# Software-pipelined emission order in the first modulation and standard-projection loop: second-half low-part subtract and its matmuls issued one trip later

A Trainium2 kernel in Tile, reviewed for correctness before it was run.

## The reference

~~~python
import jax, jax.numpy as jnp
from jax import lax
import numpy as np
D_MODEL = 1024
BATCH = 1
SEQ = 1024
DEPTH = 1
N_BRANCH = 4
MIX = D_MODEL // 4
ML_HEADS = 4
ML_DH = MIX // ML_HEADS
ML_CHUNK = 64
GLA_HEADS = 4
GLA_DH = MIX // GLA_HEADS
GLA_RANK = 16
GLA_TAU = 16.0
GLA_CHUNK = 16
CONF_WIDTH = 31
SC_WIDTH = 3
FFN_WIDTH = 3
FFN_HIDDEN = ((8 * D_MODEL // 3 + 255) // 256) * 256
EPS = 1e-6
IN_SPLITS = (
    ("ml_q", MIX), ("ml_k", MIX), ("ml_v", MIX), ("ml_o", MIX),
    ("ml_i", ML_HEADS), ("ml_f", ML_HEADS),
    ("gla_q", MIX), ("gla_k", MIX), ("gla_v", MIX), ("gla_r", MIX), ("gla_a", GLA_RANK),
    ("conf", 2 * MIX),
    ("sc", 3 * MIX),
    ("gate", N_BRANCH * D_MODEL),
)
IN_WIDTH = sum(w for _, w in IN_SPLITS)
kernel_name = "hybrid_gated_mlstm_gla_conformer_shortconv_block"
def rms_norm(x, g):
    xf = x.astype(jnp.float32)
    y = xf * lax.rsqrt(jnp.mean(xf * xf, axis=-1, keepdims=True) + EPS)
    return (y * g.astype(jnp.float32)).astype(x.dtype)
def layer_norm(x, g, b):
    xf = x.astype(jnp.float32)
    mu = jnp.mean(xf, axis=-1, keepdims=True)
    xc = xf - mu
    y = xc * lax.rsqrt(jnp.mean(xc * xc, axis=-1, keepdims=True) + EPS)
    return (y * g.astype(jnp.float32) + b.astype(jnp.float32)).astype(x.dtype)
def head_rms_norm(t, g, n_heads):
    Bn, S, H, d = t.shape
    tf = t.astype(jnp.float32)
    y = tf * lax.rsqrt(jnp.mean(tf * tf, axis=-1, keepdims=True) + EPS)
    y = y * g.astype(jnp.float32).reshape(n_heads, d)
    return y.reshape(Bn, S, H * d)
def causal_dwconv(x, w):
    K, C = w.shape
    return lax.conv_general_dilated(
        x, w[:, None, :].astype(x.dtype), window_strides=(1,), padding=[(K - 1, 0)],
        dimension_numbers=("NWC", "WIO", "NWC"), feature_group_count=C)
def split_columns(proj):
    out = {}
    off = 0
    for name, width in IN_SPLITS:
        out[name] = proj[..., off:off + width]
        off += width
    return out
def split_heads(t, n_heads):
    return t.reshape(t.shape[:2] + (n_heads, t.shape[-1] // n_heads))
def to_chunks(t, L):
    Bn, S, H = t.shape[:3]
    t = t.reshape((Bn, S // L, L, H) + t.shape[3:])
    return jnp.moveaxis(t, (1, 3), (0, 2))
def from_chunks(t):
    NC, Bn, H, L = t.shape[:4]
    t = jnp.moveaxis(t, (0, 2), (1, 3))
    return t.reshape((Bn, NC * L, H) + t.shape[4:])
def mlstm_chunked(q, k, v, i_pre, f_pre):
    f32 = jnp.float32
    Bn, S, H, Dk = q.shape
    Dv = v.shape[-1]
    L = ML_CHUNK
    xs = (to_chunks(q.astype(f32) * (Dk ** -0.5), L), to_chunks(k.astype(f32), L),
          to_chunks(v.astype(f32), L), to_chunks(i_pre.astype(f32), L),
          to_chunks(jax.nn.log_sigmoid(f_pre.astype(f32)), L))
    causal = jnp.tril(jnp.ones((L, L), dtype=bool))
    def step(carry, chunk):
        C, n, m = carry
        qc, kc, vc, ic, fc = chunk
        b = jnp.cumsum(fc, axis=-1)
        logD = jnp.where(causal, b[..., :, None] - b[..., None, :] + ic[..., None, :], -jnp.inf)
        g = b + m[..., None]
        mt = jnp.maximum(g, jnp.max(logD, axis=-1))
        w_inter = jnp.exp(g - mt)
        qk = jnp.einsum('bhtd,bhsd->bhts', qc, kc) * jnp.exp(logD - mt[..., None])
        num = (w_inter[..., None] * jnp.einsum('bhtd,bhde->bhte', qc, C)
               + jnp.einsum('bhts,bhse->bhte', qk, vc))
        den = w_inter * jnp.einsum('bhtd,bhd->bht', qc, n) + jnp.sum(qk, axis=-1)
        h = num / jnp.maximum(jnp.abs(den), jnp.exp(-mt))[..., None]
        bL = b[..., -1]
        a = bL[..., None] - b + ic
        m_new = jnp.maximum(bL + m, jnp.max(a, axis=-1))
        w = jnp.exp(a - m_new[..., None])
        decay = jnp.exp(bL + m - m_new)
        C = decay[..., None, None] * C + jnp.einsum('bhs,bhsd,bhse->bhde', w, kc, vc)
        n = decay[..., None] * n + jnp.einsum('bhs,bhsd->bhd', w, kc)
        return (C, n, m_new), h
    init = (jnp.zeros((Bn, H, Dk, Dv), f32), jnp.zeros((Bn, H, Dk), f32), jnp.zeros((Bn, H), f32))
    _, h = lax.scan(step, init, xs)
    return from_chunks(h)
def gla_chunked(q, k, v, log_a):
    f32 = jnp.float32
    Bn, S, H, Dk = q.shape
    Dv = v.shape[-1]
    L = GLA_CHUNK
    xs = (to_chunks(q.astype(f32) * (Dk ** -0.5), L), to_chunks(k.astype(f32), L),
          to_chunks(v.astype(f32), L), to_chunks(log_a.astype(f32), L))
    causal = jnp.tril(jnp.ones((L, L), dtype=bool))
    def step(state, chunk):
        qc, kc, vc, lac = chunk
        b = jnp.cumsum(lac, axis=2)
        bL = b[:, :, -1:, :]
        q_dec = qc * jnp.exp(b)
        attn = jnp.where(causal, jnp.einsum('bhtd,bhsd->bhts', q_dec, kc * jnp.exp(-b)), 0.0)
        o = jnp.einsum('bhtd,bhde->bhte', q_dec, state) + jnp.einsum('bhts,bhse->bhte', attn, vc)
        k_dec = kc * jnp.exp(bL - b)
        state = jnp.exp(bL[:, :, 0, :])[..., None] * state + jnp.einsum('bhsd,bhse->bhde', k_dec, vc)
        return state, o
    _, o = lax.scan(step, jnp.zeros((Bn, H, Dk, Dv), f32), xs)
    return from_chunks(o)
def token_mixer(h, w_in, ml_i_bias, ml_f_bias, ml_norm_g, w_ml_out, gla_w_a2, gla_a_bias,
                gla_norm_g, w_gla_out, conf_dw_w, conf_dw_b, conf_ln_g, conf_ln_b, w_conf_out,
                conf_out_b, sc_dw_w, w_sc_out, merge_gate_b, w_o):
    Bn, S, _ = h.shape
    p = split_columns(h @ w_in)
    ml = mlstm_chunked(split_heads(p["ml_q"], ML_HEADS), split_heads(p["ml_k"], ML_HEADS),
                       split_heads(p["ml_v"], ML_HEADS), p["ml_i"] + ml_i_bias, p["ml_f"] + ml_f_bias)
    ml = head_rms_norm(ml, ml_norm_g, ML_HEADS).astype(h.dtype)
    y_ml = (ml * jax.nn.sigmoid(p["ml_o"])) @ w_ml_out
    log_a = jax.nn.log_sigmoid((p["gla_a"] @ gla_w_a2 + gla_a_bias).astype(jnp.float32)) / GLA_TAU
    gl = gla_chunked(split_heads(p["gla_q"], GLA_HEADS), split_heads(p["gla_k"], GLA_HEADS),
                     split_heads(p["gla_v"], GLA_HEADS), split_heads(log_a, GLA_HEADS))
    gl = head_rms_norm(gl, gla_norm_g, GLA_HEADS).astype(h.dtype)
    y_gla = (gl * jax.nn.silu(p["gla_r"])) @ w_gla_out
    a, g = jnp.split(p["conf"], 2, axis=-1)
    u = causal_dwconv(a * jax.nn.sigmoid(g), conf_dw_w) + conf_dw_b
    u = jax.nn.silu(layer_norm(u, conf_ln_g, conf_ln_b))
    y_conf = u @ w_conf_out + conf_out_b
    bg, cg, xv = jnp.split(p["sc"], 3, axis=-1)
    y_sc = (bg * causal_dwconv(cg * xv, sc_dw_w)) @ w_sc_out
    gates = jax.nn.sigmoid(p["gate"] + merge_gate_b).reshape(Bn, S, N_BRANCH, D_MODEL)
    merged = (gates[:, :, 0] * y_ml + gates[:, :, 1] * y_gla
              + gates[:, :, 2] * y_conf + gates[:, :, 3] * y_sc)
    return merged @ w_o
def conv_ffn(h, w_up, dw_w, w_down):
    u = causal_dwconv(h @ w_up, dw_w)
    a, v = jnp.split(u, 2, axis=-1)
    return (jax.nn.silu(a) * v) @ w_down
def setup_inputs(seed: int = 0) -> dict:
    key = jax.random.key(seed)
    keys = list(jax.random.split(key, 40))
    def nrm(shape, scale):
        return jax.random.normal(keys.pop(), shape, jnp.float32) * scale
    L = DEPTH
    D = D_MODEL
    return {
        "x": nrm((BATCH, SEQ, D), 1.0),
        "c": nrm((BATCH, D), 1.0),
        "ada_w": nrm((L, D, 6 * D), 0.5 * D ** -0.5),
        "ada_b": nrm((L, 6 * D), 0.02),
        "tm_pre_g": 1.0 + nrm((L, D), 0.05),
        "tm_post_g": 1.0 + nrm((L, D), 0.05),
        "cm_pre_g": 1.0 + nrm((L, D), 0.05),
        "cm_post_g": 1.0 + nrm((L, D), 0.05),
        "w_in": nrm((L, D, IN_WIDTH), D ** -0.5),
        "ml_i_bias": nrm((L, ML_HEADS), 0.1),
        "ml_f_bias": 3.0 + nrm((L, ML_HEADS), 0.5),
        "ml_norm_g": 1.0 + nrm((L, MIX), 0.05),
        "w_ml_out": nrm((L, MIX, D), MIX ** -0.5),
        "gla_w_a2": nrm((L, GLA_RANK, MIX), GLA_RANK ** -0.5),
        "gla_a_bias": nrm((L, MIX), 0.1),
        "gla_norm_g": 1.0 + nrm((L, MIX), 0.05),
        "w_gla_out": nrm((L, MIX, D), MIX ** -0.5),
        "conf_dw_w": nrm((L, CONF_WIDTH, MIX), CONF_WIDTH ** -0.5),
        "conf_dw_b": nrm((L, MIX), 0.02),
        "conf_ln_g": 1.0 + nrm((L, MIX), 0.05),
        "conf_ln_b": nrm((L, MIX), 0.02),
        "w_conf_out": nrm((L, MIX, D), MIX ** -0.5),
        "conf_out_b": nrm((L, D), 0.02),
        "sc_dw_w": nrm((L, SC_WIDTH, MIX), SC_WIDTH ** -0.5),
        "w_sc_out": nrm((L, MIX, D), MIX ** -0.5),
        "merge_gate_b": nrm((L, N_BRANCH * D), 0.02),
        "w_o": nrm((L, D, D), D ** -0.5),
        "ffn_w_up": nrm((L, D, 2 * FFN_HIDDEN), D ** -0.5),
        "ffn_dw_w": nrm((L, FFN_WIDTH, 2 * FFN_HIDDEN), FFN_WIDTH ** -0.5),
        "ffn_w_down": nrm((L, FFN_HIDDEN, D), FFN_HIDDEN ** -0.5),
    }
def reference(x, c, ada_w, ada_b, tm_pre_g, tm_post_g, cm_pre_g, cm_post_g, w_in, ml_i_bias,
              ml_f_bias, ml_norm_g, w_ml_out, gla_w_a2, gla_a_bias, gla_norm_g, w_gla_out,
              conf_dw_w, conf_dw_b, conf_ln_g, conf_ln_b, w_conf_out, conf_out_b, sc_dw_w,
              w_sc_out, merge_gate_b, w_o, ffn_w_up, ffn_dw_w, ffn_w_down):
    c_act = jax.nn.silu(c)
    for l in range(DEPTH):
        mod = (c_act @ ada_w[l] + ada_b[l])[:, None, :]
        sh_t, sc_t, g_t, sh_c, sc_c, g_c = jnp.split(mod, 6, axis=-1)
        h = rms_norm(x, tm_pre_g[l]) * (1.0 + sc_t) + sh_t
        y = token_mixer(h, w_in[l], ml_i_bias[l], ml_f_bias[l], ml_norm_g[l], w_ml_out[l],
                        gla_w_a2[l], gla_a_bias[l], gla_norm_g[l], w_gla_out[l], conf_dw_w[l],
                        conf_dw_b[l], conf_ln_g[l], conf_ln_b[l], w_conf_out[l], conf_out_b[l],
                        sc_dw_w[l], w_sc_out[l], merge_gate_b[l], w_o[l])
        x = x + g_t * rms_norm(y, tm_post_g[l])
        h = rms_norm(x, cm_pre_g[l]) * (1.0 + sc_c) + sh_c
        y = conv_ffn(h, ffn_w_up[l], ffn_dw_w[l], ffn_w_down[l])
        x = x + g_c * rms_norm(y, cm_post_g[l])
    return x
_drawn_inputs = setup_inputs
def setup_inputs(seed=0):
    import zlib
    import numpy as np
    out = dict(_drawn_inputs(seed))
    spreads = {}
    factors = {'tm_post_g': 3.828,
     'cm_pre_g': 2.903,
     'cm_post_g': 3.894,
     'ml_i_bias': 64.0,
     'ml_norm_g': 8.0,
     'gla_a_bias': 8.0,
     'gla_norm_g': 8.0,
     'conf_dw_b': 8.0,
     'conf_ln_g': 8.0,
     'conf_ln_b': 40.845,
     'conf_out_b': 29.215,
     'merge_gate_b': 8.0}
    for name, (base, spread) in spreads.items():
        noise = np.random.default_rng([zlib.crc32(name.encode()), seed]).standard_normal(out[name].shape)
        drawn = base * np.exp(spread * noise) if base else spread * noise
        out[name] = __import__('jax').numpy.asarray(drawn.astype(out[name].dtype))
    for name, factor in factors.items():
        out[name] = (out[name] * factor).astype(out[name].dtype)
    return out
~~~

## The kernel before

This version passed the check below.

Parts that the change does not touch are left out, as marked.

~~~python
from contextlib import ExitStack
import numpy as np
import concourse.bass as bass
import concourse.tile as tile
from concourse import mybir
from concourse._compat import with_exitstack
F32 = mybir.dt.float32
F32R = mybir.dt.float32r
U32 = mybir.dt.uint32
AF = mybir.ActivationFunctionType
ALU = mybir.AluOpType
AX = mybir.AxisListType
P = 128
S = 1024
D = 1024
HS = 512
KT = D // P
NB = 4
MIX = 256
HEADS = 4
DH = 64
NCH = S // P
CONF_W = 31
EARLY = 16
EP = (3, 2, 2)
# ... lines 26 to 28 left out
FIN_POOL = ((0, 1, 2), (0, 2))
W3 = 4
NX = 4
W0 = 14
N_FIRST = 8
W_POOL = (3,)
ML_RATE = 1.3
C_RATE = 0.45
LE = 3
LN = (4, 5)
VL = 8
C_TURN = 9
C_RATE2 = 0.85
GLA_RATE = 2.0
IN_ORDER = {"P": "G", "G": "G", "E": "", "O": "", "F": "", "W": "T"}
POOL_LO = range(8)
FFN = 2816
NF = FFN // P
EPS = 1e-6
TAU = 16.0
OFF = dict(q=0, k=256, v=512, o=768, i=1024, f=1028, gq=1032, gk=1288, gv=1544, gr=1800, ga=2056,
           ca=2072, cg=2328, sb=2584, sc=2840, sx=3096, gate=3352)
PROJ = ["sc", "sx", "sb", "ca", "cg", "q", "k", "v", "o", "gq", "gk", "gv", "gr"]
TILE_OF = {"misc": 0}
for _n, _nm in enumerate(PROJ):
    TILE_OF[_nm] = 1 + 2 * _n
NPROJ = 1 + 2 * len(PROJ)
PCOL = {}
# ... lines 57 to 62 left out
NPAR = _c
def pack(inputs):
# ... lines 65 to 68 left out
    def halves(w):
        return ktiles(w).reshape(P, 2, 4 * P).transpose(1, 0, 2)
    x = np.ascontiguousarray(f["x"][0].T.reshape(KT, P, S).transpose(1, 0, 2))
    ada = g("ada_w")
    ada_t = np.ascontiguousarray(ada.T).reshape(48, P, D)
    ada_k = ada[:, 4 * P:8 * P].reshape(KT, P, 4, P).transpose(2, 1, 0, 3).reshape(4, P, D)
    ada_a = np.stack([ada_t[8:16], np.concatenate([ada_t[0:4], ada_k])])
    ccol = f["c"].reshape(KT, P).T
    ada_b = ada_t[16:].reshape(16, 2, P, D).transpose(0, 2, 1, 3)
    w_in = g("w_in")
# ... lines 79 to 94 left out
    wb = np.stack(wb)
    wo = np.stack([halves(g("w_o")[:, P * n:P * n + P]) for n in range(KT)])
    wu = np.stack([halves(g("ffn_w_up")[:, P * n:P * n + P]) for n in range(2 * NF)])
    wd = g("ffn_w_down").reshape(NF, P, 2, HS).transpose(0, 2, 1, 3)
# ... lines 99 to 125 left out
def trunk_layer(ctx: ExitStack, tc: tile.TileContext, I, out, dump=None, stop=None):
# ... lines 127 to 137 left out
    V, A, G, T = (InOrder(e, n) for e, n in ((nc.vector, "V"), (nc.scalar, "A"), (nc.gpsimd, "G"), (nc.tensor, "T")))
    sb = ctx.enter_context(tc.tile_pool(name="sb", bufs=1))
    dr = ctx.enter_context(tc.tile_pool(name="dr", bufs=1, space=bass.MemoryType.DRAM))
# ... lines 141 to 143 left out
    def new(tag, shape, dt=F32, bufs=1, pool=sb):
        uid[0] += 1
        return pool.tile(shape, dt, tag=tag, name=f"{tag}_{uid[0]}", bufs=bufs)
    c4 = lambda shape=(P, S): new("c4", list(shape), bufs=4)
    def pool(name):
        st = ctx.enter_context(ExitStack())
        return st, st.enter_context(tc.tile_pool(name=name, bufs=1))
    mgp, mgpool = pool("mgp")
    pb_ = ctx.enter_context(tc.tile_pool(name="pb", bufs=1, space=bass.MemoryType.PSUM))
# ... lines 153 to 155 left out
    HH = (slice(0, HS), slice(HS, S))
    xt = new("mg", [P, KT, S], pool=mgpool)
    cbc = new("mi", [P, D])
    cth = c4()
    nc.sync.dma_start(cbc, I["c"][0].partition_broadcast(P))
    ada = [new(t, [P, 4, D]) for t in ("T1", "T2", "T4")]
    ada_sc = [ada[k // 4][:, k % 4, :] for k in range(KT)]
    ada_sh = [ada[2][:, k, :] for k in range(4)]
    xload = lambda k: nc.sync.dma_start(xt[:, k, :], I["x"][:, k, :])
    scload = lambda k: nc.sync.dma_start(ada_sc[k], I["ada_a"][0, k])
    scload(0)
    ccol = new("ccol", [P, 2, KT], pool=mgpool)
    nc.scalar.dma_start(ccol[:, 0], I["ccol"])
    par = new("par", [P, NPAR])
    cst = new("cst", [P, 2, P])
    umask = new("umask", [P, P], U32)
    a2 = new("a2", [96, MIX])
    ident, neg = cst[:, 0, :], cst[:, 1, :]
    one = new("one", [P, 1])
    V.memset(one, 1.0)
    ones = one.broadcast_to([P, P])
    zer = new("zer", [P, 1])
    V.memset(zer, 0.0)
    def pc(nm, n=0, w=1):
        o = PCOL[nm][0] + n
        return par[:, o:o + w]
    bdm = new("bdm", [P, 2])
    V.memset(bdm, 0.0)
    V.memset(bdm[0:DH, 0:1], 0.125)
    V.memset(bdm[DH:P, 1:2], 0.125)
    last = [None]
    def rstd_cols(ssq, n, scale, eng=None, dst=None):
        e = eng or G
        w = new("rs", [P, 4, 32], bufs=2)
        v, s, r, t = (w[:, i, 0:n] for i in range(4))
        V.tensor_scalar(v, ssq, scale, EPS, ALU.mult, ALU.add)
        A.activation(s, v, AF.Sqrt)
        last[0] = V.reciprocal(r, s).ins
        e.tensor_tensor(t, r, r, ALU.mult)
        e.tensor_tensor(t, t, v, ALU.mult)
        e.tensor_scalar(t, t, -0.5, 1.5, ALU.mult, ALU.add)
        last[0] = e.tensor_tensor(r if dst is None else dst, r, t, ALU.mult).ins
        return r if dst is None else dst
    def col_sums(src, n):
        ps = mps()
        for j in range(n):
            pe_last[0] = T.matmul(ps[:, j:j + 1], src[:, j * P:(j + 1) * P], one, start=True, stop=True).ins
        return ps[:, 0:n]
    def rows_bc(r, n, ps):
        for a in range(n):
            pe_last[0] = T.matmul(ps[:, a * P:(a + 1) * P], r[:, a:a + 1].broadcast_to([P, P]), ident,
                                  start=True, stop=True).ins
    def rows_dma(cols, n, dst, pool):
        ps = mps()
        T.transpose(ps[0:n, 0:P], cols, ident)
        rt = new("rt", [8, P], pool=pool)
        V.tensor_copy(rt[0:n], ps[0:n, 0:P])
        d = new(f"drow{uid[0]}", [n * P], pool=dr)
        nc.sync.dma_start(d.rearrange("(a p) -> a p", p=P), rt[0:n])
        nc.sync.dma_start(dst, d.partition_broadcast(P))
    vl, hl, pe_last = [None], [None], [None]
    def split(src, hi, lo, eng=None, bias=None):
        if bias is None:
            hl[0] = A.copy(hi, src).ins
            vl[0] = (eng or V).tensor_tensor(lo, src, hi.bitcast(F32), ALU.subtract).ins
        else:
            A.activation(hi, src, AF.Identity, bias=bias)
            last[0] = V.scalar_tensor_tensor(lo, src, bias, hi.bitcast(F32), ALU.add, ALU.subtract).ins
    def wsplit(src, eng=None):
        hi = new("wh", [P, HS], F32R, bufs=4)
        lo = new("wl", [P, HS], F32R, bufs=4)
        split(src, hi, lo, eng)
        return hi, lo
    def wslab(ap, eng=None):
        raw = new("wr", [P, HS], bufs=3)
        nc.sync.dma_start(raw, ap)
        return wsplit(raw, eng)
    BT = dict([("11", "B11"), ("12", "T3"), ("22", "B22"), ("T1", "T1"), ("T2", "T2"), ("T3", "T3"),
               ("T4", "T4")])
    BM, lm = {}, [None]
    def new_bm(*names):
        for nm in names:
            if nm == "21":
                ts = [new("B21", [P, HS], F32R, bufs=8) for _ in range(8)]
                BM[nm] = [(ts[2 * kk], ts[2 * kk + 1]) for kk in range(4)]
            else:
                t = new(BT[nm], [P, 2, 4, HS], F32R)
                BM[nm] = [(t[:, 0, kk, :], t[:, 1, kk, :]) for kk in range(4)]
    def h_split(nm, kk, src, eng=None, bias=None):
        split(src, *BM[nm][kk], eng, bias)
    def prod(ps, w, nm, start):
        hi, lo = w
        for kk in range(4):
            bh, bl = BM[nm][kk]
            ws = slice(kk * P, (kk + 1) * P)
            T.matmul(ps, hi[:, ws], bh, start=(start and kk == 0), stop=False, skip_group_check=not start)
            T.matmul(ps, hi[:, ws], bl, start=False, stop=False, skip_group_check=not start)
            lm[0] = T.matmul(ps, lo[:, ws], bh, start=False, stop=(kk == 3), skip_group_check=not start).ins
    def combos(kk, b11, b12, b21, b22):
        tt = {}
        tm = [c4((P, 2, HS)), c4((P, 2, HS))]
        for nm, a_, b_ in (("T1", b12, b11), ("T2", b22, "T1"), ("T3", b22, b12), ("T4", "T2", b21)):
            tt[nm] = tm[len(tt) // 2][:, len(tt) % 2, :]
            (V if nm == "T4" else G).tensor_tensor(tt[nm], tt.get(a_, a_) if isinstance(a_, str) else a_,
                                                   tt[b_] if isinstance(b_, str) else b_, ALU.subtract)
            h_split(nm, kk, tt[nm])
    wz = new("one16", [P, HS], mybir.dt.bfloat16)
    V.memset(wz, 0.0)
    def warm_up(n):
        ps = mps()
        for _ in range(n):
            T.matmul(ps, wz[:, 0:P], wz, start=True, stop=True)
    A.activation(new("rs", [P, 4, 32], bufs=2)[:, 0, 0:1], one, AF.Tanh)
    for hs in HH:
        A.activation(cth[:, hs], cbc[:, hs], AF.Tanh, scale=0.5)
        V.scalar_tensor_tensor(cbc[:, hs], cth[:, hs], 1.0, cbc[:, hs], ALU.add, ALU.mult)
    A.activation(ccol[:, 1], ccol[:, 0], AF.Tanh, scale=0.5)
    V.scalar_tensor_tensor(ccol[:, 0], ccol[:, 1], 1.0, ccol[:, 0], ALU.add, ALU.mult)
    tc.keep_in_program_order(A.activation(new("rs", [P, 4, 32], bufs=2)[:, 0, 0:1], one, AF.Sqrt))
    warm_up(W0)
    def par_cst():
        nc.sync.dma_start(par, I["par"])
        nc.scalar.dma_start(cst, I["cst"])
        nc.scalar.dma_start(umask, I["umask"])
        for r in (64, 80):
            nc.scalar.dma_start(a2[r:r + 16, :], I["a2"])
    mod = new("mod", [P, 48])
    sx = new("sx", [P, NCH])
    rbc = new("rbc", [P, S], pool=mgpool)
    new_bm("11", "12", "21", "22")
    X = lambda k, h: BM[("11", "12", "21", "22")[2 * (k // 4) + h]][k % 4]
    std = [[mps(), mps()] for _ in range(3)]
    dps = mps()
    pre = new("pre", [P, 3, KT], pool=mgpool)
    sw = {}
    pin = tc.keep_in_program_order
    def std_w(q_):
        for i in range(3):
            std_slab(i, q_)
    def std_slab(i, q_):
        ap = I["wp"][TILE_OF[("cg", "ca", "misc")[i]], q_]
        if i < 2:
            sw[i, q_] = wslab(ap, G)
            return
        raw, hi = new("wr", [P, HS], bufs=3), new("wh", [P, HS], F32R, bufs=4)
        nc.sync.dma_start(raw, ap)
        A.copy(hi, raw)
        twin = lambda t: t.rearrange("p (k m) -> p k m", k=4)[:, :, 32:56]
        G.tensor_tensor(twin(hi), twin(raw), twin(hi.bitcast(F32)), ALU.subtract)
        sw[i, q_] = hi, None
    def std_k(i, k, hs=(0, 1)):
        hi, lo = sw[i, k // 4]
        parts = ((hi, 0), (hi, 1), (lo, 0))[0:2 if i == 2 else 3]
        for j, (w, s) in enumerate(parts):
            for h in hs:
                T.matmul(std[i][h], w[:, k % 4 * P:(k % 4 + 1) * P], X(k, h)[s], start=(k == 0 and j == 0),
                         stop=(k == KT - 1 and j == len(parts) - 1))
    par_cst()
    std_slab(0, 0)
    for hs in HH:
        nc.sync.dma_start(xt[:, 0, hs], I["x"][:, 0, hs])
    loads_at = {0: ("x1", "s1"), 1: ("x2", "s2"), 2: ("x3", "s3"), 3: ("x4", "x5", "s4"), 4: ("x6", "w", "x7", "s5"),
                5: ("s6", "s7", "h0", "h1"), 6: ("h2", "h3", "h4", "h5", "h6", "h7")}
    sqs_at = {1: (1,), 2: (2,), 3: (3,), 4: (4, 5), 5: (6, 7)}
    sqs = {}
    def more(k):
        for w in loads_at.get(k, ()):
            if w == "w":
                std_w(1)
            elif w[0] == "h":
                if w == "h4":
                    t = new("T1", [P, 4, D])
                    ada_sh.extend(t[:, i, :] for i in range(4))
                i = int(w[1])
                nc.sync.dma_start(ada_sh[i], I["ada_a"][1, i])
            else:
                (xload if w[0] == "x" else scload)(int(w[1]))
    def square(k):
        sqs[k] = c4()
        for hs in (HH[1], HH[0]):
            A.activation(sqs[k][:, hs], xt[:, k, hs], AF.Square)
    def lo0(k):
        hi, lo = X(k, 0)
        return pin(V.scalar_tensor_tensor(lo, xt[:, k, HH[0]], mod[:, 8 + k:9 + k], hi.bitcast(F32), ALU.mult,
                                          ALU.subtract)).ins
    def dot(k):
        if k == 0:
            pin(V.scalar_tensor_tensor(pre[:, 1], pc("ada_b", 8, 8), 1.0, pc("tm_pre", 0, 8), ALU.add, ALU.mult))
        w0 = ada_sc[k]
        pin(V.scalar_tensor_tensor(w0, w0, 0.5, cbc, ALU.mult, ALU.mult, accum_out=pre[:, 0, k:k + 1]))
        A.activation(mod[:, 8 + k:9 + k], pre[:, 0, k:k + 1], AF.Identity, bias=pre[:, 1, k:k + 1],
                     scale=pc("tm_pre", k))
    def scaled(k):
        sc = mod[:, 8 + k:9 + k]
        x1 = xt[:, k, HH[1]]
        hi0 = A.activation(X(k, 0)[0], xt[:, k, HH[0]], AF.Copy, scale=sc).ins
        if k == 0:
            with tc.issue_after(hi0):
                square(0)
        A.activation(x1, x1, AF.Copy, scale=sc)
        hi1, lo1 = X(k, 1)
        A.copy(hi1, x1)
        x1s.append((lo1, x1, hi1))
        if k == 0:
            for i in (1, 2):
                with tc.issue_after(hi0):
                    std_slab(i, 0)
            more(0)
    x1s = []
    for k in range(KT):
        if k:
            more(k)
        for j in sqs_at.get(k, ()):
            square(j)
        dot(k)
        scaled(k)
        if k == 0:
            lo0(0)
        for j in sqs_at.get(k, ()):
            pin(V.tensor_tensor(sqs[0], sqs[0], sqs[j], ALU.add))
        if k == 6:
            pcs = dps[:, 16:16 + NCH]
            for j in range(NCH):
                pe_last[0] = T.matmul(pcs[:, j:j + 1], sqs[0][:, j * P:(j + 1) * P], one, start=True, stop=True).ins
            pin(V.tensor_copy(sx, pcs))
            rw = new("rs", [P, 4, 32], bufs=2)
            rv, rs_, r0, rt = (rw[:, i, 0:NCH] for i in range(4))
            pin(V.tensor_scalar(rv, sx, 1.0 / D, EPS, ALU.mult, ALU.add))
            A.activation(rs_, rv, AF.Sqrt)
        if k == 7:
            pin(V.reciprocal(r0, rs_))
            pin(V.tensor_tensor(rt, r0, r0, ALU.mult))
            pin(V.tensor_tensor(rt, rt, rv, ALU.mult))
            pin(V.tensor_scalar(rt, rt, -0.5, 1.5, ALU.mult, ALU.add))
            pin(V.tensor_tensor(r0, r0, rt, ALU.mult))
            with tc.high_priority():
                for h in range(2):
                    ps = mps()
                    rows_bc(r0[:, 4 * h:4 * h + 4], 4, ps)
                    A.copy(rbc[:, HH[h]], ps)
        if k:
            lo0(k)
        pin(V.tensor_tensor(x1s[k][0], x1s[k][1], x1s[k][2].bitcast(F32), ALU.subtract))
        if k == 0:
            for h in range(2):
                for i in range(3):
                    std_k(i, k, (h,))
        else:
            with tc.issue_after(pe_last[0]) if k == 7 else ExitStack():
                if k == 7:
                    std_k(2, 6)
                for i in range(2 if k == 6 else 3):
                    std_k(i, k)
    hpar = new("hpar", [P, 64])
    mgbh, shd = hpar[:, 0:32], hpar[:, 44:48]
    xh = lambda k, h: xt[:, k, HH[h]]
    bias = lambda k: mod[:, k:k + 1]
    def normed(k, h, eng=V):
        if h == 0:
            pin(V.scalar_tensor_tensor(xh(k, h), xh(k, h), mod[:, 8 + k:9 + k], rbc[:, HH[h]], ALU.mult, ALU.mult))
        else:
            eng.tensor_tensor(xh(k, h), xh(k, h), rbc[:, HH[h]], ALU.mult)
    los = []
    def split0(k):
        hi, lo = BM["11" if k < 4 else "21"][k % 4]
        los.append(pin(V.scalar_tensor_tensor(lo, xh(k, 0), bias(k), hi.bitcast(F32), ALU.add, ALU.subtract)).ins)
    def shift(k):
        w1 = ada_sh[k]
        if k < 4:
            pin(V.scalar_tensor_tensor(w1, w1, 1.0, cbc, ALU.mult, ALU.mult, accum_out=pre[:, 2, k:k + 1]))
        else:
            for kt in range(KT):
                T.matmul(dps[:, k:k + 1], w1[:, kt * P:(kt + 1) * P], ccol[:, 0, kt:kt + 1], start=(kt == 0),
                         stop=(kt == KT - 1))
        A.activation(bias(k), pre[:, 2, k:k + 1] if k < 4 else dps[:, k:k + 1], AF.Identity,
                     bias=pc("ada_b", k), scale=0.5)
    cgca = [[new("s2" + "abcd"[2 * i + h], [P, HS]) for h in range(2)] for i in range(2)]
    mi = c4()
    def evict():
        for h in range(2):
            for i in range(2):
                V.tensor_tensor(cgca[i][h], std[i][h], rbc[:, HH[h]], ALU.mult)
            V.tensor_tensor(mi[:, HH[h]], std[2][h], rbc[:, HH[h]], ALU.mult)
    for i in range(4, KT):
        shift(i)
    for k in range(KT):
        if k % 4 == 0:
            if k:
                split0(3)
                with tc.issue_after(los[3]):
                    evict()
            if k == 0:
                for i in range(4):
                    shift(i)
        sh = bias(k)
        normed(k, 0)
        A.activation(BM["11" if k < 4 else "21"][k % 4][0], xh(k, 0), AF.Identity, bias=sh)
        if k % 4:
            split0(k - 1)
    split0(KT - 1)
    V.tensor_tensor(shd, mod[:, 4:8], mod[:, 0:4], ALU.subtract)
    def shift_part():
        shr = [mps(), mps()]
        for h in range(2):
            rows_bc(mod[:, 4 * h:4 * h + 4], 4, shr[h])
        for i in range(3):
            w = c4()
            nc.sync.dma_start(w, I["wt"][i])
            for h in range(2):
                V.scalar_tensor_tensor(w[:, HH[h]], w[:, HH[h]], 1.0, shr[h], ALU.mult, ALU.mult,
                                       accum_out=sbp[:, h, i:i + 1])
        V.tensor_tensor(sbias, sbp[:, 0], sbp[:, 1], ALU.add)
        V.tensor_scalar(hpar[:, 43:44], sbias[:, 0:1], 0.5, None, ALU.mult)
    sbias = hpar[:, 40:43]
    sbp = hpar[:, 48:54].rearrange("p (a b) -> p a b", a=2)
    def operands():
        t2 = [t[:, i, :] for t in (c4((P, 2, HS)), c4((P, 2, HS))) for i in range(2)]
        for kk in range(4):
            normed(kk, 1, G)
            with tc.issue_after(los[4 + kk]):
                normed(kk + 4, 1)
            G.tensor_tensor(xh(kk, 0), xh(kk, 1), xh(kk, 0), ALU.subtract)
            G.tensor_tensor(t2[kk], xh(kk + 4, 1), xh(kk, 0), ALU.subtract)
            yield
        new_bm("T2")
        for kk in range(4):
            h_split("T2", kk, t2[kk], bias=bias(kk + 4))
            if kk % 2:
                yield
        new_bm("T1")
        for kk in range(4):
            h_split("T1", kk, xh(kk, 0), G)
            G.tensor_tensor(xh(kk, 1), xh(kk + 4, 1), xh(kk, 1), ALU.subtract)
            V.tensor_tensor(xh(kk + 4, 0), t2[kk], xh(kk + 4, 0), ALU.subtract)
            if kk % 2:
                yield
        new_bm("T3")
        for kk in range(4):
            h_split("T3", kk, xh(kk, 1), bias=shd[:, kk:kk + 1])
            if kk % 2:
                yield
        new_bm("T4")
        for kk in range(4):
            h_split("T4", kk, xh(kk + 4, 0), G)
        new_bm("22")
        for kk in range(4):
            h_split("22", kk, xh(kk + 4, 1), bias=bias(kk + 4))
        yield
    room = {"wr": 3, "wx": 0, "B21": 0}
    held = {}
    def slab(ap=None, tag=None):
        tag = tag or max(room, key=lambda t: room[t])
        assert room[tag]
        room[tag] -= 1
        t = new(tag, [P, HS], bufs=dict(wr=3, wx=NX, B21=8)[tag], pool=mx if tag == "wx" else sb)
        held[id(t)] = (t, tag)
        if ap is not None:
            nc.sync.dma_start(t, ap)
        return t
    def free(*ts):
        for t in ts:
            room[held.pop(id(t))[1]] += 1
    def tsplit(t, eng=None):
        w = wsplit(t, eng)
        free(t)
        return w
    dz = new("dz", [16, P, 2, HS], pool=dr)
    wnext = []
    def gate_first(n, p, following=None):
        def fetch(n, p, q_):
            wnext.append(tsplit(slab(I["wg"][8 * n + 2 * p, q_])))
        if not wnext:
            fetch(n, p, 0)
            fetch(n, p, 1)
        t = c4((P, 2, HS))
        ps = mps()
        prod(ps, wnext.pop(0), "11", True)
        if following:
            fetch(*following, 0)
        A.copy(t[:, 0, :], ps)
        yield
        prod(ps, wnext.pop(0), "21", False)
        if following:
            fetch(*following, 1)
        A.copy(t[:, 1, :], ps)
        nc.sync.dma_start(dz[4 * n + p], t)
        yield
    order = [(n, p) for n in (3, 2, 0, 1) for p in range(4)]
    og = operands()
    first = order[0:N_FIRST]
    todo = [(n, p, q_) for q_ in range(2) for n, p in first]
    accs, t = [], []
    def fetch_first():
        if todo:
            eng = G if 2 * N_FIRST - len(todo) in W_POOL else V
            n, p, q_ = todo.pop(0)
            wnext.append(tsplit(slab(I["wg"][8 * n + 2 * p, q_]), eng))
    fetch_first()
    for q_ in range(2):
        for i, (n, p) in enumerate(first):
            if q_ == 0:
                accs.append(mps())
            if i % 2 == 0:
                t = c4((P, 2, HS))
            prod(accs[i], wnext.pop(), ("11", "21")[q_], q_ == 0)
            fetch_first()
            A.copy(t[:, i % 2, :], accs[i])
            nc.sync.dma_start(dz[4 * n + p, :, q_, :], t[:, i % 2, :])
            next(og, None)
    for _ in og:
        pass
    shift_part()
    for h in range(2):
        A.activation(cgca[0][h], cgca[0][h], AF.Tanh, scale=0.5, bias=hpar[:, 43:44])
        V.tensor_scalar(cgca[1][h], cgca[1][h], sbias[:, 1:2], None, ALU.add)
        V.scalar_tensor_tensor(cgca[0][h], cgca[0][h], 1.0, cgca[1][h], ALU.add, ALU.mult)
    V.tensor_scalar(mi, mi, sbias[:, 2:3], None, ALU.add)
    dmi = new("dmi", [64, S], pool=dr)
    nc.sync.dma_start(dmi, mi[0:64, :])
    V.tensor_scalar(mgbh, pc("mgb", 0, 32), 0.5, None, ALU.mult)
    V.tensor_scalar(hpar[:, 32:34], pc("mlg", 0, 2), 0.5, None, ALU.mult)
    V.tensor_scalar(hpar[:, 34:36], pc("glag", 0, 2), 0.5, None, ALU.mult)
    V.tensor_scalar(hpar[:, 36:38], pc("clg", 0, 2), 0.5, None, ALU.mult)
    V.tensor_scalar(hpar[:, 38:40], pc("clb", 0, 2), 0.5, None, ALU.mult)
    if stop == "A":
        return
    mgp.close()
    ordered[0] = IN_ORDER["P"]
    mxp, mx = pool("mxp")
    s1 = lambda shape=(P, MIX): new("s1", list(shape), bufs=5, pool=mx)
    p4 = lambda shape: new("p4", list(shape), bufs=2, pool=mx)
    big = lambda t, shape: new(t, shape, pool=mx)
    room.update(wx=NX)
    pend, bgs, bgc = [], [], []
    def flush():
        while pend:
            pend.pop(0)()
    owed = [0.0, 0.0]
    def pull(rate=1.0, crate=0.0):
        for i, (gens, r) in enumerate(((bgs, rate), (bgc, crate))):
            owed[i] += r
            while owed[i] >= 1.0:
                owed[i] -= 1.0
                while gens:
                    try:
                        next(gens[0])
                        break
                    except StopIteration:
                        gens.pop(0)
    def drain():
        while bgs or bgc:
            pull(1.0, 1.0)
    def loads(aps):
# ... lines 609 to 666 left out
    PAD = CONF_W - 1
# ... lines 668 to 956 left out
    SB, NSB = 32, P // 32
# ... lines 958 to 1094 left out
    exp_, ex = pool("exp")
    merged = new("mg", [P, KT, S], pool=mgpool)
    room.update(wx=0, B21=8)
    modp = new("modp", [P, 2, 32], pool=ex)
# ... lines 1099 to 1211 left out
    MH = []
# ... lines 1213 to 1219 left out
    for h in range(2):
        for d in range(KT - 2):
            mh_split(d, HH[h])
        with tc.high_priority():
            tanh(*prev[:2], *prev[4:], HH[h])
            gate_out(*prev, (h,))
        for d in range(KT - 2, KT):
            mh_split(d, HH[h])
    dump("mg", merged)
# ... lines 1229 to 1232 left out
    fzp, fz = pool("fz")
    dx1 = new("dx1", [P, KT, S], pool=dr)
    y = new("mg", [P, KT, S], pool=mgpool)
    xs_n = [0]
    def x_slab(d, o, n):
# ... lines 1238 to 1241 left out
    def out_norm(t0, n):
# ... lines 1243 to 1246 left out
        sxy = c4((P, n))
        for d in range(KT):
            pg = mps()
            ps = pg[:, 0:n]
            for q_ in range(2):
                hi, lo = wslab(I["wo"][d, q_])
                for kk in range(4):
                    k = 4 * q_ + kk
                    for i, (w, s) in enumerate(((hi, 0), (hi, 1), (lo, 0))):
                        lm[0] = T.matmul(ps, w[:, kk * P:(kk + 1) * P], MH[k][:, s, o],
                                         start=(k == 0 and i == 0), stop=(k == KT - 1 and i == 2)).ins
            g1 = mod[:, 16 + d:17 + d]
            sq = ss if d == 0 else c4((P, 2, n))
# ... lines 1260 to 1265 left out
            xy = sxy if d == 0 else xr
            eng = V if d == KT - 1 else G
            eng.tensor_tensor(xy, xr, y[:, d, o], ALU.mult)
            if d:
# ... lines 1270 to 1291 left out
        bcs = [bct[:, 0, :], bct[:, 1, :]]
        for d in range(KT):
            yd = y[:, d, o]
            xr = x_slab(d, o, n)
            with tc.issue_after(r2_ins):
                V.tensor_tensor(yd, bcs[0], yd, ALU.mult)
            G.tensor_tensor(yd, yd, xr, ALU.add)
# ... lines 1299 to 1315 left out
    def wpair(src, early=False, eng=None):
        i = 0 if early else wn[0] % 10
        wn[0] += 1 - early
        if i < 4:
            hi = new("wh", [P, HS], F32R, bufs=4)
            lo = new("wl", [P, HS], F32R, bufs=4)
        else:
            hi = new("fh", [P, HS], F32R, bufs=6, pool=ff)
            lo = new("fl", [P, HS], F32R, bufs=6, pool=ff)
        split(src, hi, lo, eng)
        return hi, lo
    def raw_w(ap, early=False):
        i = 0 if early else wn[1] % 7
# ... lines 1329 to 1348 left out
    n0, n1, ep = out_norm(0, HS), out_norm(HS, HS), early_products()
    for _ in range(KT):
        next(n0)
    for m in N01:
        for _ in range(m):
            next(n1)
        next(n0)
    for _ in range(KT - sum(N01)):
        next(n1)
        next(n0)
# ... lines 1359 to 1450 left out
    NK = NF // 2
# ... lines 1452 to 1555 left out
    for d in range(4):
        V.tensor_tensor(us[d], ps1[d], us[d], ALU.add)
        V.tensor_tensor(c22[d], c22[d], us[d], ALU.add)
        add_sq(1, c22[d], False, V)
    xo = {1: r2[0:KT], 0: g22[0:KT]}
    for h in (1, 0):
        for d in range(KT):
            load(xo[h][d], dx1[:, d, HH[h]])
    y1, y0 = c12 + c22, c11 + us
# ... lines 1565 to 1593 left out
    for i, ds in enumerate(((0, 1, 2, 3), (4, 5, 6, 7))):
        with tc.issue_after(vls[VL + 2 * i]):
            finals(ds)
    QH = HS // 2
    QS = (slice(0, QH), slice(QH, HS))
# ... lines 1599 to 1653 left out
    rest_sums(1)
    with tc.issue_after(last[0]):
        r = scale_of(1)
    with tc.issue_after(last[0]):
        finish_out(0, bc, range(NV0, 4))
    warm_up(W3)
    finish_out(1, scales(r), range(4))
_OUTS = [((1, S, D), "float32")]
def kernel(**inputs):
# ... lines 1663 to 1666 left out
    for name, a in pack(inputs).items():
        arrays[f"in_{name}_dram"] = a
        I[name] = nc.dram_tensor(f"in_{name}_dram", a.shape, mybir.dt.from_np(a.dtype), kind="ExternalInput").ap()
    out = nc.dram_tensor("out_0_dram", (P, KT, S), F32, kind="ExternalOutput").ap()
    with tile.TileContext(nc, schedule_with_timeline_sim=True) as tc:
        trunk_layer(tc, I, out)
    r = _run(nc, [arrays], core_ids=[0])
# ... lines 1674 to 1676 left out
~~~

## The change

In the opening loop over the eight k-tiles, the VectorEngine's second-half residual subtract and the three standard projections' matmuls for tile k are moved behind the scale dot product of tile k+1. The aim is to have each tile's modulation column ready earlier, so that the ScalarEngine can begin scaling the next tile while the VectorEngine finishes the previous residual. Two helpers, `lo1` and `std_at`, hold the moved code. The last tile is handled at the end of its own trip, so the loop still finishes with all products emitted.

~~~diff
--- before.py
+++ after.py
@@ -361,14 +361,31 @@
                 with tc.issue_after(hi0):
                     std_slab(i, 0)
             more(0)
     x1s = []
+    def lo1(k):
+        lo, x1, hi = x1s[k]
+        pin(V.tensor_tensor(lo, x1, hi.bitcast(F32), ALU.subtract))
+    def std_at(k):
+        if k == 0:
+            for h in range(2):
+                for i in range(3):
+                    std_k(i, k, (h,))
+        else:
+            with tc.issue_after(pe_last[0]) if k == 7 else ExitStack():
+                if k == 7:
+                    std_k(2, 6)
+                for i in range(2 if k == 6 else 3):
+                    std_k(i, k)
     for k in range(KT):
         if k:
             more(k)
         for j in sqs_at.get(k, ()):
             square(j)
         dot(k)
+        if k:
+            lo1(k - 1)
+            std_at(k - 1)
         scaled(k)
         if k == 0:
             lo0(0)
         for j in sqs_at.get(k, ()):
@@ -394,19 +411,11 @@
                     rows_bc(r0[:, 4 * h:4 * h + 4], 4, ps)
                     A.copy(rbc[:, HH[h]], ps)
         if k:
             lo0(k)
-        pin(V.tensor_tensor(x1s[k][0], x1s[k][1], x1s[k][2].bitcast(F32), ALU.subtract))
-        if k == 0:
-            for h in range(2):
-                for i in range(3):
-                    std_k(i, k, (h,))
-        else:
-            with tc.issue_after(pe_last[0]) if k == 7 else ExitStack():
-                if k == 7:
-                    std_k(2, 6)
-                for i in range(2 if k == 6 else 3):
-                    std_k(i, k)
+        if k == KT - 1:
+            lo1(k)
+            std_at(k)
     hpar = new("hpar", [P, 64])
     mgbh, shd = hpar[:, 0:32], hpar[:, 44:48]
     xh = lambda k, h: xt[:, k, HH[h]]
     bias = lambda k: mod[:, k:k + 1]
~~~

## The check

The check is the build for the chip, then a run in the instruction-level simulator with its race detector on. The run must end, and the outputs must be finite and agree with the reference within bounds. The ways it can end:

A. it passes
B. a data race: two accesses to the same memory (SBUF, PSUM or DRAM) that nothing orders, a PSUM bank conflict among them
C. a semaphore race: a wait that different increments can meet, or an increment or clear that is not ordered with a wait and can change what the wait sees
D. deadlock or hang: instructions wait on each other for ever, whether the build finds the cycle, the simulator stops, or the run times out
E. NaN or inf turns up in an output or on the way
F. wrong values: finite, but they differ from the reference by more than the check allows
G. a read of memory that was never written or still holds another tile's data, or an access out of bounds
H. the build refuses the kernel: no space, an operand or instruction that the hardware rules do not allow, or a check of the builder such as low-precision accumulation
I. the chip stops the program with an error

## The review, before the run

The change reorders emission only. The arithmetic, tiles and access patterns are the same, so the risks are program-order dependences, slot cycles and the pinned VectorE order.

**Coverage.** Trips 1 to 7 call `lo1(k - 1)` and `std_at(k - 1)`, which covers tiles 0 to 6. `if k == KT - 1` adds tile 7. Each tile is handled exactly once and in ascending k. `start=(k == 0 and j == 0)` still comes first in each of the six `std` banks, and `stop` still comes last.

**Operands of `lo1(k-1)`.** `x1s[k-1]` was appended by `scaled(k-1)` in the previous trip. Nothing between writes `xt[:, k-1, HH[1]]` or the `hi` half. `square(j)` only reads xt, and j is never below the current k there. `normed` and the later in-place updates come after the loop. The local `lo1` inside `scaled` shadows the new function harmlessly.

**Operands of `std_at(k-1)`.** `lo0(k-1)` was emitted at the end of trip k-1, or inside trip 0 for tile 0. `lo1(k-1)` comes just before. So every `X(k,h)` half has its write traced before its matmul read, and Tile adds the semaphore. `sw[i, 0]` exists after `scaled(0)`. `sw[i, 1]` exists from `more(4)` and is first used by `std_at(4)` in trip 5.

**`wh` slots (least trusted place).** The tag has 4 buffers. Slabs (0..2, 0) take three. `std_w(1)` in `more(4)` wants three more, so the fifth and sixth must wait for `sw[*,0]`, whose last readers are `std_k(i,3)`. Before, these were emitted ahead of `more(4)`. Now they are traced after it, in the same trip.

A cycle would need `std_at(3)` to depend on the waiting `A.copy`. `std_at(3)` needs `lo1(3)`, which is pinned behind VectorE's part of `dot(4)`. That part needs `cbc` and `ada_sc[4]`, loaded by "s4" in `more(3)`. `lo1(3)` also needs ScalarE's `hi1` of tile 3, emitted a trip earlier. None of these follows the blocked copy, even if ScalarE ran strictly in program order. TensorE has no work in `std_w`. The release depends on accessors, and the slot is given at first write, so this costs at most a stall.

**`wl` and `wr`.** Four `wl` tiles fit in 4 slots. The six `wr` tiles reuse 3 slots that the first three splits free, with no dependence on the moved matmuls.

**`c4`.** `sqs[0]` lives throughout while the others cycle through three slots. `square(7)` may need the slot of `sqs[4]`, freed by trip 4's add. That add now stands behind `lo1(3)`, which is available. There is no cycle.

**Pinned VectorE order.** It is `dot(k)`, `lo1(k-1)`, the square adds, the statistics, `lo0(k)`. At k=6, `tensor_copy(sx, pcs)` waits for the `pcs` matmuls. If TensorE is in order, these wait for `std_at(5)`, and so for `lo1(5)`, which is earlier in VectorE order. At k=7 the reciprocal follows `lo1(6)`, and `rows_bc` follows `std_at(6)`. Every edge points backward.

**PSUM.** Six `std` banks, `dps` and one spare make eight. First writes keep the order of `std` (h outer, i inner), then `dps` at k=6, then the two row-broadcast tiles. No accumulation group shares a bank differently than before.

**`issue_after(pe_last[0])`.** `std_at(7)` runs after `rows_bc`, so `pe_last[0]` is the same last broadcast matmul as before. `std_at(6)` still omits `std_k(2, 6)`, which `std_at(7)` emits first.

**After the loop.** `evict`, and the rewrites of `BM["11"]` and `BM["21"]`, are traced after all eight `std_at` calls, so the WAR and RAW orders hold.

**Numerics.** The same operations are accumulated in the same k order, so the results should match those of the version that passed.

Chances: A 94%, B 1%, C 0.5%, D 2.5%, E 0.3%, F 0.7%, G 0.5%, H 0.4%, I 0.1%.

Forecast: A

## The result

The version passed the check. It also gave the right result on a Trainium2 chip.

## An earlier try

An earlier version of this change read memory that it had not written, or went out of bounds:

~~~text
RuntimeError: Attempt to read data for sbuf tensor T3_23_119 (id: 27) accessed memory that's uninitialized
~~~

From that version to this one:

~~~diff
--- before.py
+++ after.py
@@ -359,26 +359,38 @@
         if k == 0:
             for i in (1, 2):
                 with tc.issue_after(hi0):
                     std_slab(i, 0)
             more(0)
     x1s = []
     def lo1(k):
         lo, x1, hi = x1s[k]
         pin(V.tensor_tensor(lo, x1, hi.bitcast(F32), ALU.subtract))
+    def std_at(k):
+        if k == 0:
+            for h in range(2):
+                for i in range(3):
+                    std_k(i, k, (h,))
+        else:
+            with tc.issue_after(pe_last[0]) if k == 7 else ExitStack():
+                if k == 7:
+                    std_k(2, 6)
+                for i in range(2 if k == 6 else 3):
+                    std_k(i, k)
     for k in range(KT):
         if k:
             more(k)
         for j in sqs_at.get(k, ()):
             square(j)
         dot(k)
         if k:
             lo1(k - 1)
+            std_at(k - 1)
         scaled(k)
         if k == 0:
             lo0(0)
         for j in sqs_at.get(k, ()):
             pin(V.tensor_tensor(sqs[0], sqs[0], sqs[j], ALU.add))
         if k == 6:
             pcs = dps[:, 16:16 + NCH]
             for j in range(NCH):
                 pe_last[0] = T.matmul(pcs[:, j:j + 1], sqs[0][:, j * P:(j + 1) * P], one, start=True, stop=True).ins
@@ -396,28 +408,19 @@
             with tc.high_priority():
                 for h in range(2):
                     ps = mps()
                     rows_bc(r0[:, 4 * h:4 * h + 4], 4, ps)
                     A.copy(rbc[:, HH[h]], ps)
         if k:
             lo0(k)
         if k == KT - 1:
             lo1(k)
-        if k == 0:
-            for h in range(2):
-                for i in range(3):
-                    std_k(i, k, (h,))
-        else:
-            with tc.issue_after(pe_last[0]) if k == 7 else ExitStack():
-                if k == 7:
-                    std_k(2, 6)
-                for i in range(2 if k == 6 else 3):
-                    std_k(i, k)
+            std_at(k)
     hpar = new("hpar", [P, 64])
     mgbh, shd = hpar[:, 0:32], hpar[:, 44:48]
     xh = lambda k, h: xt[:, k, HH[h]]
     bias = lambda k: mod[:, k:k + 1]
     def normed(k, h, eng=V):
         if h == 0:
             pin(V.scalar_tensor_tensor(xh(k, h), xh(k, h), mod[:, 8 + k:9 + k], rbc[:, HH[h]], ALU.mult, ALU.mult))
         else:
             eng.tensor_tensor(xh(k, h), xh(k, h), rbc[:, HH[h]], ALU.mult)
~~~

## Why

**The residual write must be traced before its matmuls.** `std_k` multiplies by both halves of a split operand: `parts = ((hi, 0), (hi, 1), (lo, 0))` takes `X(k, h)[s]` with s = 1, the low part. For h = 1 that low part is written only by `pin(V.tensor_tensor(lo, x1, hi.bitcast(F32), ALU.subtract))` in `lo1`. Tile takes dependences from code order, so the write must come first. Here `lo1(k - 1)` stands directly above `std_at(k - 1)`, and tile 7 gets `lo1(k)` then `std_at(k)`.

The earlier try decides this point. It had already moved `lo1` one trip later, but left the matmuls at the end of trip k. In trip 0 of that version the h = 0 matmuls were sound, because `lo0(0)` had been traced. The h = 1 matmuls read `X(0, 1)[1]`, while `lo1(0)` came only in trip 1.

`X(0, 1)` is `BM["12"][0]`, and `BT` maps "12" to tag "T3". The tool named `T3_23_119` and "accessed memory that's uninitialized". No wait could repair it, since the later write is ordered after the earlier read. By the code, tiles 0 to 5 had this order in all three products and tile 6 in two of them, since `std_k(2, 6)` came in trip 7 after `lo1(6)`; only tile 7 was wholly right. The tool stopped at its first find, so the others are not shown.

**The weight slots.** `wh` has `bufs=4`. Three are taken by the slabs of `q_ = 0`, and `std_w(1)` in `more(4)` asks for three more. In code order the waiters, the second and third of those copies, stand first. The holder's last reads, `std_at(3)`, stand after them in the same trip; before the change they stood ahead.

No cycle arises. `std_at(3)` needs VectorE's `lo1(3)`, which is pinned behind the VectorE part of `dot(4)`. That part needs `cbc` and the "s4" load of `more(3)`. The ScalarE copy `A.copy(hi1, x1)` for tile 3 was traced in trip 3, ahead of the waiting copies.

A small slip here would be to move that `hi1` copy into `lo1` as well. If ScalarE kept code order, tile 3's copy would then sit behind the blocked `wh` copy that waits for it. This was not run.

**The square tiles.** `c4` has four slots. The slot of `sqs[4]`, which `sqs[7]` may reuse, is freed by an add in trip 4. That add follows `lo1(3)` on VectorE, as it did before the change; `lo1(3)` has moved from before `dot(4)` to after it. The inputs of `lo1(3)` all come earlier, so no cycle arises here.

**Accumulation.** `start=(k == 0 and j == 0)` still opens each `std` group, and tile 7 closes it. `std_at(6)` omits i = 2, and `std_at(7)` begins with `std_k(2, 6)`, so that group keeps its k order. At k = 7 `pe_last[0]` is still the last matmul of `rows_bc`, because `std_at(7)` stays after it. Calling `std_at(7)` above the statistics would have tied it to the `pcs` matmuls instead. This was not run.

**What the evidence does not settle.** The runs show the pass and the failure of the half-moved version. They do not show which engines were stalled by the slots, whether the loop became faster, or what `InOrder` does in the lines left out.

## On a chip

This version also gave the right result on a Trainium2 chip, so correctness there rests on a run and not on the simulator pass alone. Whether the new order saves time on the chip is open; no timing is shown.

## The review in hindsight

The forecast was right. The step that decided it was "So every `X(k,h)` half has its write traced before its matmul read, and Tile adds the semaphore." That is precisely the order the earlier try lacked, and the review reached it by following `lo0` and `lo1` to the operands of `std_k` for each tile.

The review gave "least trusted" to the `wh` slots. That was a fair choice for this version, since it is where the code order of waiter and holder truly changed, and its trace of `lo1(3)` back through `dot(4)` and "s4" holds.

One thin spot is the PSUM line. "Six `std` banks, `dps` and one spare make eight" rests on `mps`, whose definition is left out above. The safer argument is that the order of first writes is unchanged, which the review also gives. The remark that the `c4` add "now stands behind `lo1(3)`" describes no change, since that add stood behind it before as well.

## What to carry to other kernels

When a producer is moved to a later trip of an unrolled loop under Tile, move with it every reader of its output that would otherwise be traced ahead of it, and check every trip; here each tile has its own part of the buffers, so no trip finds older data there. Tile orders by code order, so a read traced ahead of its only write becomes a read of unwritten memory and not a wait. Then recount the slots of tags whose last reader moved past a new allocation, and follow that reader's inputs to see that none depends on the waiting write or, if the engine keeps code order, stands behind the waiting write on the same engine.
